# A change to a kernel

A Trainium2 kernel in raw Bass. Each change is traced through the code before it is run; then its result is given, and at the end why.

## The inputs

From the reference program:

~~~python
D_MODEL = 1024
BATCH = 1
SEQ = 512
DEPTH = 2
GRID_W = 64
CTX_LEN = 256
N_EVEN = (DEPTH + 1) // 2
N_ODD = DEPTH // 2
MLA_HEADS = 8
MLA_Q_RANK = 384
MLA_KV_RANK = 256
MLA_NOPE = 64
MLA_ROPE = 32
MLA_V = 64
MLA_QK = MLA_NOPE + MLA_ROPE
GQA_HEADS = 8
GQA_KV_HEADS = 2
GQA_DIM = 64
EVEN_SPLITS = (MLA_Q_RANK, MLA_KV_RANK, MLA_ROPE, GQA_HEADS * GQA_DIM,
               GQA_KV_HEADS * GQA_DIM, GQA_KV_HEADS * GQA_DIM)
EVEN_IN = sum(EVEN_SPLITS)
EVEN_MIX = MLA_HEADS * MLA_V + GQA_HEADS * GQA_DIM
MLSTM_HEADS = 8
MLSTM_QK = 64
MLSTM_V = 128
MLSTM_CONV = 3
MLSTM_CHUNK = 64
ODD_SPLITS = (2 * MLSTM_HEADS * MLSTM_QK, MLSTM_HEADS * MLSTM_V, MLSTM_HEADS * MLSTM_V, 4 * MLSTM_HEADS)
ODD_IN = sum(ODD_SPLITS)
D_FF = 2816
FFN_CONV = 3
Q_BLOCK = 128
ROPE_THETA = 10000.0
EPS = 1e-6
HEAD_DIM = 64
ATTN_HEADS = 8
KV_HEADS = 2
Q_PER_KV = ATTN_HEADS // KV_HEADS
ATTN_WIDTH = ATTN_HEADS * HEAD_DIM
KV_WIDTH = KV_HEADS * HEAD_DIM
WINDOW = 128
BLOCK = 128
def setup_inputs(seed=0):
    out = dict(first_inputs(seed))
    for name, value in second_inputs(seed + 1).items():
        if name != "x":
            out[name + "_2"] = value
    return out
def setup_inputs(seed=0):
    import zlib
    import numpy as np
    out = dict(_drawn_inputs(seed))
    spreads = {}
    factors = {'norm1_g': 4.199,
     'norm2_g': 2.668,
     'ffn_conv_b': 8.0,
     'mla_qa_g': 8.0,
     'mla_w_qb': 2.957,
     'mla_kva_g': 8.0,
     'mla_q_g': 8.0,
     'mla_k_g': 8.0,
     'gqa_q_g': 8.0,
     'gqa_k_g': 8.0,
     'ml_conv_b': 40.434,
     'ml_out_g': 6.998,
     'b_mod_2': 3.332,
     'g_post_2': 8.046,
     'sink_2': 24.367,
     'conv_b_2': 8.0}
    for name, (base, spread) in spreads.items():
        noise = np.random.default_rng([zlib.crc32(name.encode()), seed]).standard_normal(out[name].shape)
        drawn = base * np.exp(spread * noise) if base else spread * noise
        out[name] = __import__('jax').numpy.asarray(drawn.astype(out[name].dtype))
    for name, factor in factors.items():
        out[name] = (out[name] * factor).astype(out[name].dtype)
    return out
~~~

## The kernel

This version passes the check below. Parts that the changes do not touch are left out, as marked.

~~~python
from contextlib import ExitStack
import numpy as np
import concourse.bass as bass
from concourse import mybir
F32 = mybir.dt.float32
F32R = mybir.dt.float32r
ALU = mybir.AluOpType
AF = mybir.ActivationFunctionType
AX = mybir.AxisListType.X
P = 128
D = 1024
KD = D // P
CTX, LAT = 256, 512
TOK = CTX + LAT
HEADS = 8
# ... lines 16 to 24 left out
PARAMS = {}
# ... lines 26 to 33 left out
    PARAMS[_name] = _n
    _n += _w
NPARAM = _n
# ... lines 37 to 170 left out
def numbered():
    ph = plan()
    for a, p in zip(ph, ph[1:]):
        if p[0] == "norm" and a[0] == "jobs":
            last = a[1][3:3 + KD] if p[1]["id"] == "a1" else a[1][-KD:]
# ... lines 176 to 192 left out
        self.at, self.known, self.sems = {}, False, {}
# ... lines 194 to 201 left out
    def wait_ge(self, sem, value):
        if value > self.seen.get(id(sem), 0):
            self.eng.wait_ge(sem, value)
            self.seen[id(sem)] = value
    def own(self):
        return self.steps.sems[self.name], self.count
    def mark(self, *key):
        self.count += 1
        self.also(*key)
        return self.steps.sems[self.name], 1
# ... lines 212 to 214 left out
def build_program(nc, dram, step):
# ... lines 216 to 219 left out
    def sb(name, shape, off, dt=F32):
        return nc.alloc_sbuf_tensor_at(name, shape, dt, offset=base + int(off * kb))
# ... lines 222 to 229 left out
    T = [sb(f"T{i}", [P, TOK], 173 + 3 * i)[:, :] for i in range(6)]
    TR = sb("TR", [P, 4, LAT], 191)
    rope = {"G": (TR[:, 0, :], TR[:, 1, :]), "M": (TR[0:96, 2, :], TR[0:96, 3, :])}
    CONST = sb("CONST", [P, 7, P], 199)
    IDENT, ONES, BLK64, ROTG, ROTM, GE, LE = (CONST[:, i, :] for i in range(7))
    PAR = sb("PAR", [P, NPARAM], 202.5)
# ... lines 236 to 248 left out
    GQ = sb("GQ", [P, 4, TOK], 155)
    GK = sb("GK", [P, 1, TOK], 167)
    VG = sb("VG", [P, 6, P], 170)
    MQ = sb("MQ", [96, HEADS, TOK], 24)
    MK = sb("MK", [96, HEADS, TOK], 48)
# ... lines 254 to 264 left out
    MV = sb("MV", [P, 6, HEADS, P + 1], 124)
    OS = sb("OS", [P, KD, LAT], 148.25)
# ... lines 267 to 270 left out
    SQT = sb("SQT", [P, 4, TOK], 104)
    SK = sb("SK", [P, 1, TOK], 116)
    SV = sb("SV", [P, 6, P], 119)
    GA = sb("GA", [P, 4, TOK], 122)
    UF = sb("UF", [P, 2, TOK], 134)
    SGF = sb("SGF", [P, 2, TOK], 140)
    CV = sb("CV", [P, 2, TOK], 146)
# ... lines 278 to 284 stand in the diff
    DFC = sb("DFC", [P, 2, 2, CTX], 44)
    DFW = sb("DFW", [P, 4, P], 68)
    YB = sb("YB", [P, KD, TOK], 104)
    ring_of = dict(CQ=CQ, CKV=CKV, GQ=GQ, GK=GK, VG=VG, MQ=MQ, VM=VM, SQT=SQT, SK=SK, SV=SV, GA=GA,
                   UF=UF, SGF=SGF, CV=CV)
    pairs = [ctx.enter_context(nc.psum_tensor(f"pair{i}", [P, D], F32)) for i in range(3)]
    side = [ctx.enter_context(nc.psum_tensor(f"side{i}", [P, LAT], F32)) for i in range(2)]
# ... lines 292 to 302 left out
    for j in jobs:
        offs.append(o)
        o += P * j.k * j.m
    def par(name, i=0, p=P):
        c = PARAMS[name] + i
        return PAR[0:p, c:c + 1]
    def par2(name, p=P):
        return PAR[0:p, PARAMS[name]:PARAMS[name] + 2]
# ... lines 311 to 317 left out
    def attn_pairs(which):
        pairs_of = []
        def pair(**kw):
            kw["b"], kw["r"] = len(pairs_of) // 2, len(pairs_of) % 2
            kw["nt"] = kw["L"] // P
            kw["wide"] = kw["L"] + (kw["sink"] is not None)
            pairs_of.append(kw)
        if which == "even":
# ... lines 326 to 355 stand in the diff
        first = x["nt"] - x["nt"] // 2
        return (0, first) if half == 0 else (first, x["nt"])
    def attn_turned(c):
        return (pairs[2][:, 0:LAT], pairs[2][:, LAT:D], side[1][:, :])[c % 3]
    def attn_pt(w, x, s, half):
        a, b = attn_half(x, half)
# ... lines 362 to 364 left out
    def ln_exp(act, dst, src, dim, key):
        n = dst.shape[0]
# ... lines 367 to 378 left out
    def gate_rows(ps, tiles):
        return ps.rearrange("p (t g x) -> p t g x", t=tiles, g=4)[:, :, :, 0:4]
# ... lines 381 to 402 left out
    def gate_columns_pe(pe, take, free, part):
        take(2)
        if part == 0:
            pe.wait_ge(*step("wrows"))
            for t in range(6):
                ins = nc.tensor.transpose(pairs[2][:, t * P:t * P + P], T[4][:, t * P:t * P + P], IDENT)
            ins.then_inc(*pe.mark("wcols"))
            free[2] = [("wread",)]
        else:
            pe.wait_ge(*step("nerows"))
            for t in range(4):
                nc.tensor.transpose(pairs[2][:, t * P:t * P + P], GR[:, 0, CTX + t * P:CTX + t * P + P], IDENT)
            for t in range(4):
                ins = nc.tensor.transpose(pairs[2][:, LAT + t * P:LAT + t * P + P], T[0][:, CTX + t * P:CTX + t * P + P], IDENT)
            ins.then_inc(*pe.mark("gcols"))
            free[2] = [("neread",)]
    def mlstm_pe(pe, mm, take, free):
# ... lines 420 to 483 left out
        def scores(h):
# ... lines 485 to 493 left out
            ins.then_inc(*pe.mark("ms", h))
# ... lines 495 to 534 left out
    def gate_rows_act(act, A):
        G, nM = GR[:, 0, :], GR[:, 1, :]
        act.wait_ge(*step("edges"))
# ... lines 538 to 547 left out
    def mlstm_act(act, A):
# ... lines 549 to 571 left out
        def high(h):
            act.wait_ge(*step("hmul", h))
            nc.scalar.copy(LH[:, h, :], OS[:, h, :]).then_inc(*act.mark("hhi", h))
# ... lines 575 to 584 left out
    def gate_rows_dve(dve, V, part):
        TT, STT, TS = V.tensor_tensor, V.scalar_tensor_tensor, V.tensor_scalar
# ... lines 587 to 589 left out
        if part == 1:
# ... lines 591 to 593 left out
            STT(F, nM, 0.0, T[5], ALU.min, ALU.subtract).then_inc(*dve.mark())
            dve.wait_ge(*dve.own())
            V.tensor_tensor_scan(S2[f, :], one[f, :], F[f, :], 0.0, ALU.mult, ALU.add).then_inc(*dve.mark())
        if part == 2:
            V.tensor_tensor_scan(S2[b, CTX - 1::-1], one[b, 0:CTX], F[b, CTX - 1::-1], 0.0, ALU.mult, ALU.add).then_inc(*dve.mark())
            dve.wait_ge(*dve.own())
            V.tensor_tensor_scan(S2[b, TOK - 1:CTX - 1:-1], one[b, 0:LAT], F[b, TOK - 1:CTX - 1:-1], S2[b, 0:1], ALU.mult, ALU.add).then_inc(*dve.mark())
            dve.wait_ge(*dve.own())
            TT(G, G, S2, ALU.subtract).then_inc(*dve.mark())
# ... lines 603 to 608 left out
        if part == 4:
            dve.wait_ge(*dve.own())
            TS(nM, M, -1.0, None, ALU.mult).then_inc(*dve.mark())
            dve.wait_ge(*dve.own())
            TT(M[:, CTX:TOK], mlat, S2[:, CTX:TOK], ALU.subtract).then_inc(*dve.mark())
        if part == 5:
# ... lines 615 to 623 left out
            TS(STAT[:, 12:16], STAT[:, 0:4], -1.0, None, ALU.mult).then_inc(*dve.mark())
            TT(STAT[:, 16:20], STAT[:, 4:8], STAT[:, 0:4], ALU.subtract).then_inc(*dve.mark("edges"))
        if part == 6:
            V.memset(MV[:, :, :, P:P + 1], 1.0).then_inc(*dve.mark("vones"))
            V.tensor_copy(MBAND[:, 0, :], IDENT).then_inc(*dve.mark())
            V.tensor_copy(MBAND[:, 1:3, :], CONST[:, 5:7, :]).then_inc(*dve.mark("mband"))
# ... lines 630 to 640 left out
    def mlstm_dve(dve, V):
        TT, STT, TS = V.tensor_tensor, V.scalar_tensor_tensor, V.tensor_scalar
        dve.wait_ge(*step("rb"))
        V.tensor_copy(RB, side[1][:, 0:32]).then_inc(*dve.mark("rbread"))
        def weights(i):
# ... lines 646 to 648 left out
            for d in range(2):
                w = WC[:, 4 * d + i].unsqueeze(3).to_broadcast([P, 6, 2, 64])
                STT(key_weighted(d).rearrange("p t (s x) -> p t s x", s=2), pairs[i % 2][:, 0:TOK].rearrange("p (t s x) -> p t s x", t=6, s=2),
                    0.125, w, ALU.mult, ALU.mult).then_inc(*dve.mark("kw", i, d))
        def queries(i, d):
            dve.wait_ge(*step("ma", i, d))
            TT(QA[:, i, d, :], LQ[:, i, :], side[0][:, :], ALU.mult).then_inc(*dve.mark("qa", i, d))
        def chain(i):
            dve.wait_ge(*step("rbread"))
            for n in range(3):
                for d in range(2):
# ... lines 660 to 666 left out
                    STT(CST[:, i, to, d, :], CST[:, i, j, d, :], RB[:, c:c + 1], state_psum(d, 1 + n), ALU.mult, ALU.add).then_inc(*dve.mark("link", i, d, n))
# ... lines 668 to 678 left out
        def weigh(h):
            for d in range(2):
                dve.wait_ge(*step("ms", h))
                dve.wait_ge(*step("decay", h, d))
                STT(decay(h, d), score_psum(h).rearrange("p (c x) -> p c x", c=2), 0.125, decay(h, d), ALU.mult, ALU.mult).then_inc(*dve.mark("weighed", h, d))
        def mix(h):
# ... lines 685 to 692 left out
            STT(STAT[:, st:st + 8], STAT[:, st:st + 8], -1.0, STAT[:, st:st + 8], ALU.mult, ALU.max).then_inc(*dve.mark())
            dve.wait_ge(*dve.own())
            c = gate_col(h, 0)
            TT(den, den, NEC[:, :, c:c + 9:8].rearrange("p j d -> p d j"), ALU.max).then_inc(*dve.mark())
# ... lines 697 to 699 left out
            for j in range(4):
                hx = HX[:, h, j * P:j * P + P]
                TS(hx, out_psum(1, j)[:, 0:P], rec[:, 4 + j:5 + j], None, ALU.mult).then_inc(*dve.mark("back", h, j))
            for j in range(4):
                hx = HX[:, h, j * P:j * P + P]
                dve.wait_ge(*step("back", h, j))
                STT(hx, out_psum(0, j)[:, 0:P], rec[:, j:j + 1], hx, ALU.mult, ALU.add).then_inc(*dve.mark("mixed", h, j))
            dve.also("mixed", h)
        def scale(h):
            dve.wait_ge(*step("hrstd", h))
            m = STAT[:, 32 * (h % 2) + 16:32 * (h % 2) + 20]
            for j in range(4):
                hx = HX[:, h, j * P:j * P + P]
                TS(hx, hx, m[:, j:j + 1], None, ALU.mult).then_inc(*dve.mark())
            dve.also("hscaled", h)
        def gate(h):
            dve.wait_ge(*step("mt", h))
            STT(OS[:, h, :], side[1][:, :], par("out_g", h), OS[:, h, :], ALU.mult, ALU.mult).then_inc(*dve.mark("hmul", h))
        def low(h):
            dve.wait_ge(*step("hhi", h))
            dve.wait_ge(*step("mt", h))
            TT(LL[:, h, :], OS[:, h, :], LH[:, h, :].bitcast(F32), ALU.subtract).then_inc(*dve.mark("hmix", h))
# ... lines 722 to 735 left out
    def _(eng):
# ... lines 737 to 739 left out
        mm = nc.tensor.matmul
# ... lines 741 to 801 left out
        for p in phases:
            if p[0] == "cvec":
                pe.wait_ge(consts_loaded, 16 * 4)
            elif p[0] == "jobs":
                js = p[1]
                for stage, j in staged(js):
# ... lines 808 to 811 left out
                    if stage == 1:
# ... lines 813 to 820 left out
                        if j.kind == "qk" and "norm" in j.more:
                            sums(T[j.alt], BLK64 if j.more["norm"] == "BLK64" else ONES, TOK, j.m, ("ss", j.n), ("sq", j.n))
                            free[2] = [("rstd", j.n, "ln")]
                        if j.kind == "tokmaj":
                            take(2)
                            pe.wait_ge(*step("vrow", j.n))
                            for i in range(6):
                                ins = nc.tensor.transpose(pairs[2][:, i * P:i * P + P], vrow(j)[:, i * P:i * P + P], IDENT)
                            ins.then_inc(*pe.mark("vturn", j.n))
                            free[2] = [("vdone", j.n)]
                        if j.kind == "kh":
                            sums(T[j.alt], ONES, TOK, 96, ("ss", j.n), ("sq", j.n))
# ... lines 833 to 843 left out
            elif p[0] == "norm":
                q = p[1]
                n = TOK - q["t0"]
                sums(T[2], ONES, n, P, ("nss", q["id"]), ("nacc", q["id"]))
                free[2] = [("nrstd", q["id"], "ln")]
                state["hready"] = [("hlo", q["id"])]
            elif p[0] == "lownorm":
                for name, sqs in (("cq", 3), ("ckv", 2)):
                    take(2)
                    for k in range(sqs):
                        pe.wait_ge(*step("lsq", name, k))
                        for c in (0, 512):
                            e = min(TOK, c + 512)
                            ins = mm(pairs[2][:, c:e], ONES, T[k][:, c:e], start=k == 0, stop=k == sqs - 1, skip_group_check=True)
                    ins.then_inc(*pe.mark("lss", name))
                    free[2] = [("lrstd", name, "ln")]
            elif p[0] == "attn":
                w = p[1]
                prs = attn_pairs(w)
                pe.wait_ge(*step("ready", w))
                pe.wait_ge(*step("ready_act", w))
                for bank in (0, 1, 2, "side0", "side1"):
                    take(bank)
                if w != "even":
                    pe.wait_ge(*step("band", w))
# ... lines 869 to 890 stand in the diff
                    def free_scores(s):
                        if p:
                            pe.wait_ge(*step("exp", w, p - 1, s))
                    if x["split"]:
# ... lines 895 to 905 stand in the diff
                            sink(s)
                            last[s].then_inc(*pe.mark("s", w, p, s))
                    else:
# ... lines 909 to 915 stand in the diff
                def turn(p):
                    x = prs[p]
                    for s in range(2):
                        pe.wait_ge(*step("scaled", w, p, s))
                        for half in range(2):
                            c = 4 * p + 2 * s + half
# ... lines 922 to 924 left out
                            for i in range(a, b):
                                ins = nc.tensor.transpose(attn_turned(c)[:, (i - a) * P:(i - a) * P + P], T[2 * (p % 2) + s][:, i * P:i * P + P], IDENT)
                            ins.then_inc(*pe.mark("pt", w, c))
                def pv(b, half):
# ... lines 929 to 934 left out
                    for i in range(*attn_half(x, half)):
                        for s in range(2):
                            pt = (PTE if w == "even" else PTW)[b % 2][:, i, 2 * s:2 * s + 2, :]
                            ins = mm(out[64 * s:64 * s + 64, :], x["v"][s][i], pt, start=i == 0, stop=i == x["nt"] - 1, tile_position=(0, 64 * s))
# ... lines 939 to 958 left out
            elif p[0] == "fourier":
                l = p[1]
                t0 = 0 if l == 0 else CTX
                tiles = list(range(t0 // P, 6))
                pe.wait_ge(dft_loaded, 16 * 4 * (l + 1))
                for i in tiles:
# ... lines 965 to 967 left out
                    pe.wait_ge(*step("psum_read", fkey(l)))
# ... lines 969 to 974 left out
                for f in range(2):
# ... lines 976 to 978 left out
                    for i in tiles:
# ... lines 980 to 982 left out
                    for x, (cs, i) in enumerate(seq):
# ... lines 984 to 1009 left out
    def _(eng):
        act = Engine(eng, "act_done", step)
        A = nc.scalar.activation
        nsplit = [0]
        def split():
# ... lines 1015 to 1024 left out
        def epilogue(j, pr):
            n = TOK - j.t0
            ps = pairs[pr][:, 0:n]
# ... lines 1028 to 1036 left out
            elif j.kind == "keep":
                act.wait_ge(*step("mm", j.n))
                act.wait_ge(*act.own())
                A(ring_of[m["dst"]][:, m["at"], 0:n], ps, AF.Identity).then_inc(*act.mark("psum_read", j.n))
            elif j.kind == "silu":
                act.wait_ge(*step("mm", j.n))
                act.wait_ge(*act.own())
                A(ring_of[m["dst"]][:, m["at"], 0:n], ps, AF.Silu).then_inc(*act.mark("psum_read", j.n))
            elif j.kind == "krope":
# ... lines 1046 to 1049 left out
                A(KR[0:96, :], pairs[pr][0:96, 0:TOK], AF.Copy, scale=1.0).then_inc(*act.mark("psum_read", j.n))
            elif j.kind == "tokmaj":
# ... lines 1052 to 1055 left out
                act.also("psum_read", j.n)
                if m["dst"] == "MV" and m["at"] == 7:
                    gate_rows_act(act, A)
            elif j.kind == "qk":
# ... lines 1060 to 1065 left out
                else:
                    act.wait_ge(*act.own())
                    A(ring_of[m["dst"]][:, m["at"], 0:n], ps, AF.Copy, scale=m["scale"]).then_inc(*act.mark("psum_read", j.n))
# ... lines 1069 to 1074 left out
            elif j.kind == "gate":
                act.wait_ge(*step("mm", j.n))
                i = m["i"]
                if (j.layer, i) != (0, 0):
                    act.wait_ge(*step("val", *prev_val(j, 2)))
                act.wait_ge(*act.own())
                A(T[i % 2][:, 0:n], ps, AF.Identity, scale=par("ffn_w", (j.layer * 3 + 1) * FT + i), bias=par("ffn_b", j.layer * FT + i)).then_inc(*act.mark("cmid", j.n))
            elif j.kind == "val":
# ... lines 1083 to 1091 stand in the diff
                if i >= 2:
                    act.wait_ge(*step("mlsilu", i - 2))
                act.wait_ge(*act.own())
                A(T[i % 2][:, 0:n], ps, AF.Identity, scale=par("ml_w", KD + i), bias=par("ml_b", i)).then_inc(*act.mark("cmid", j.n))
                if i >= 1:
                    mlsilu(i - 1)
            elif j.kind == "osig":
# ... lines 1099 to 1107 stand in the diff
                rows = pairs[pr][:, 0:TOK]
                if r == 0:
                    act.wait_ge(*act.own())
                    A(GR[:, 0, :], rows, AF.Identity, bias=par("gate_i")).then_inc(*act.mark("psum_read", j.n))
                else:
                    act.wait_ge(*act.own())
                    A(GR[:, 1, :], rows, AF.Identity, bias=par("gate_f")).then_inc(*act.mark("psum_read", j.n))
                    act.wait_ge(*act.own())
                    A(T[5], GR[:, 1, :], AF.Abs).then_inc(*act.mark())
                    act.wait_ge(*act.own())
                    A(T[5], T[5], AF.Exp, scale=-1.0).then_inc(*act.mark())
                    act.wait_ge(*act.own())
                    A(T[5], T[5], AF.Ln, bias=1.0).then_inc(*act.mark("softplus"))
            elif j.kind == "gc":
# ... lines 1122 to 1130 stand in the diff
                act.wait_ge(*act.own())
                A(YB[:, i, 0:n], ps, AF.Copy, scale=1.0).then_inc(*act.mark())
                if i >= 2:
                    act.wait_ge(*step("pacc", j.layer, i - 2))
                act.wait_ge(*act.own())
                A(T[i % 2][:, 0:n], ps, AF.Square).then_inc(*act.mark("psum_read", j.n))
# ... lines 1137 to 1142 left out
        def mlsilu(i):
            act.wait_ge(*step("mlconv", i))
            if i < 4:
                act.wait_ge(*act.own())
                A(LQ[:, i, :], T[i % 2][:, 0:LAT], AF.Silu).then_inc(*act.mark("mlsilu", i))
            else:
                act.wait_ge(*act.own())
                A(LK[:, i - 4, :], T[i % 2], AF.Silu).then_inc(*act.mark("mlsilu", i))
        act.wait_ge(consts_loaded, 16 * 4)
        uses = [0]
        for pi, p in enumerate(phases):
# ... lines 1154 to 1156 left out
            if p[0] == "cvec":
                act.wait_ge(*act.own())
                A(CVF[:].rearrange("p b k s -> p (b k s)"), PAR[:, 0:4 * KD], AF.Silu).then_inc(*act.mark("csilu"))
                act.wait_ge(*step("eps"))
                nc.scalar.preload_act_table_set(LN_EXP)
                for _ in range(AHEAD):
                    split()
            elif p[0] == "jobs":
                js = p[1]
                for stage, j in staged(js):
                    if stage == 0:
                        split()
# ... lines 1169 to 1219 left out
            elif p[0] == "attn":
# ... lines 1221 to 1246 left out
                def out(b):
                    x = prs[2 * b]
                    j, qt = x["out"]
# ... lines 1250 to 1252 left out
                    if x["split"]:
                        nc.scalar.copy(HH[:, 4 + j:6 + j, qt * P:qt * P + P], attn_out().rearrange("p (r t) -> p r t", t=P)).then_inc(*act.mark("ohi", w, b))
                    else:
                        A(OTF[:, j, qt * P:qt * P + 2 * P], attn_out(), AF.Copy, scale=1.0).then_inc(*act.mark("oread", w, b))
# ... lines 1257 to 1273 left out
            elif p[0] == "fourier":
                l = p[1]
                t0 = 0 if l == 0 else CTX
                tiles = list(range(t0 // P, 6))
# ... lines 1278 to 1320 left out
    def _(eng):
        dve = Engine(eng, "dve_done", step)
        V = nc.vector
        TT, STT, TS = V.tensor_tensor, V.scalar_tensor_tensor, V.tensor_scalar
        nsplit = [0]
        uses = [0]
        def split():
# ... lines 1328 to 1336 left out
            TT(WL[:, j.n % NRING, 0:c], RAW[:, j.n % NRING, 0:c], WH[:, j.n % NRING, 0:c].bitcast(F32), ALU.subtract).then_inc(*dve.mark("lo", j.n))
# ... lines 1338 to 1343 left out
        def taps(dst, ps, t0, w0, w2, key):
            for a, b in conv_halves(t0):
                dve.wait_ge(*dve.own())
                STT(dst[:, a + 1:b], ps[:, a:b - 1], w0, dst[:, a + 1:b], ALU.mult, ALU.add).then_inc(*dve.mark())
                dve.wait_ge(*dve.own())
                STT(dst[:, a:b - 1], ps[:, a + 1:b], w2, dst[:, a:b - 1], ALU.mult, ALU.add).then_inc(*dve.mark())
            dve.also(*key)
        def epilogue(j, pr):
            n = TOK - j.t0
            ps = pairs[pr][:, 0:n]
            m = j.more
            if j.kind == "krope":
                dve.wait_ge(*step("psum_read", j.n))
                dve.wait_ge(*dve.own())
                TS(KR[0:96, :], KR[0:96, :], par("mk_g", p=96), None, ALU.mult).then_inc(*dve.mark("scaled", j.n))
# ... lines 1359 to 1367 left out
            elif j.kind == "val":
                i = m["i"]
                dve.wait_ge(*step("silu", j.n))
# ... lines 1371 to 1374 left out
                TT(T[2 + i % 2][:, 0:n], T[i % 2][:, 0:n], ps, ALU.mult).then_inc(*dve.mark("val", j.layer, i))
                dve.also("psum_read", j.n)
            elif j.kind == "addx":
                dve.wait_ge(*step("mm", j.n))
                for s, a, b in segs(j.t0):
                    x = X[:, m["col"], j.t0 + a:j.t0 + b]
                    dve.wait_ge(*dve.own())
                    STT(x, pairs[pr][:, a:b], modv(m["blk"], m["gate"] + m["col"], s), x, ALU.mult, ALU.add).then_inc(*dve.mark())
# ... lines 1383 to 1388 left out
            elif j.kind == "cc":
                i, l = m["at"], m["l"]
                dve.wait_ge(*step("mm", j.n))
                dve.wait_ge(*step("psum_read", j.n - 2))
                dve.wait_ge(*dve.own())
                TT(CV[:, i, 0:n], CV[:, i, 0:n], ps, ALU.mult).then_inc(*dve.mark("psum_read", j.n))
                w = [par("sc_w", (l * 3 + t) * 2 + i) for t in range(3)]
                dve.wait_ge(*dve.own())
                TS(Y[:, i, 0:n], CV[:, i, 0:n], w[1], par("sc_b", l * 2 + i), ALU.mult, ALU.add).then_inc(*dve.mark())
                taps(Y[:, i, :], CV[:, i, :], j.t0, w[0], w[2], ("yconv", l, i))
            elif j.kind == "bc":
                dve.wait_ge(*step("mm", j.n))
                dve.wait_ge(*dve.own())
                TT(Y[:, m["at"], 0:n], Y[:, m["at"], 0:n], ps, ALU.mult).then_inc(*dve.mark("psum_read", j.n))
                dve.also("ymul", j.layer, m["at"])
            elif j.kind == "gc":
                dve.wait_ge(*step("psum_read", j.n))
                dve.wait_ge(*dve.own())
                TT(Y[:, m["at"], 0:n], Y[:, m["at"], 0:n], T[m["at"]][:, 0:n], ALU.mult).then_inc(*dve.mark("ydone", j.layer, m["at"]))
            elif j.kind == "yout":
                i = m["col"]
                dve.wait_ge(*step("psum_read", j.n))
# ... lines 1411 to 1413 left out
                else:
                    dve.wait_ge(*dve.own())
                    TT(T[2][:, 0:n], T[2][:, 0:n], T[i % 2][:, 0:n], ALU.add).then_inc(*dve.mark("pacc", j.layer, i))
                if i == KD - 1:
                    dve.also("pacc", j.layer)
        def accumulate(q, k):
            n = TOK - q["t0"]
            dve.wait_ge(*step("nsq", q["id"], k))
            if k:
                dve.wait_ge(*dve.own())
                TT(T[2][:, 0:n], T[2][:, 0:n], T[k % 2][:, 0:n], ALU.add).then_inc(*dve.mark("nacc", q["id"], k))
            if k == KD - 1:
                dve.also("nacc", q["id"])
        def scale_stage(j):
            m = j.more
            if j.kind == "ada":
# ... lines 1430 to 1433 left out
                for s in range(2):
                    dve.wait_ge(*dve.own())
                    TT(MOD[:, c + s:c + 8:2], pairs[2][:, s:8:2], PAR[:, b + 4 * g:b + 4 * g + 4], ALU.add).then_inc(*dve.mark())
# ... lines 1437 to 1446 left out
            if j.kind == "qk" and "norm" in m:
# ... lines 1448 to 1451 left out
                STT(ring_of[m["dst"]][0:j.m, m["at"], :], pairs[pr][0:j.m, 0:TOK], g, R[0:j.m, :], ALU.mult, ALU.mult).then_inc(*dve.mark("scaled", j.n))
                dve.also("psum_read", j.n)
            elif j.kind == "kh":
# ... lines 1455 to 1457 left out
                STT(MK[0:64, m["at"], :], pairs[pr][0:64, 0:TOK], par("mk_g", p=64), R[0:64, :], ALU.mult, ALU.mult).then_inc(*dve.mark("psum_read", j.n))
                dve.wait_ge(*dve.own())
                TT(MK[64:96, m["at"], :], KR[64:96, :], R[64:96, :], ALU.mult).then_inc(*dve.mark("kready", j.n))
        def rope_stage(j):
# ... lines 1462 to 1470 left out
            TT(x, x, cos[0:rows, :], ALU.mult).then_inc(*dve.mark())
            t = (RT_MQ if j.more.get("dst") == "MQ" else T[4][:, 0:LAT] if j.src == "w_in_2" else RT_GQ)[0:rows, :]
            dve.wait_ge(*dve.own())
            TT(t, side[0][0:rows, :], sin[0:rows, :], ALU.mult).then_inc(*dve.mark("rotread", j.n))
            dve.wait_ge(*dve.own())
            TT(x, x, t, ALU.add).then_inc(*dve.mark("roped", j.n))
        dve.wait_ge(consts_loaded, 16 * 4)
        for pi, p in enumerate(phases):
# ... lines 1479 to 1481 left out
            if p[0] == "cvec":
# ... lines 1483 to 1487 left out
                for name, dim in (("mq_g", 96), ("gq_g", 64)):
                    dve.wait_ge(*dve.own())
                    TS(par(name), par(name), float(dim ** -0.5), None, ALU.mult).then_inc(*dve.mark())
                dve.also("xready", "a1")
            elif p[0] == "jobs":
                js = p[1]
                for stage, j in staged(js):
                    if stage == 0:
# ... lines 1496 to 1498 left out
                        if summed(j) or j.kind == "tokmaj":
                            side_jobs = [x for x in js[:i] if x.alt == j.alt and (summed(x) or x.kind == "tokmaj")]
                            last = side_jobs[-1] if side_jobs else None
                            step.at[("sqfree", j.n)] = step.at.get(("ss" if summed(last) else "vturn", last.n), ("dve_done", 0)) if last else ("dve_done", 0)
                            step.at[("ssfree", j.n)] = step.at[("sqfree", j.n)]
                            side_jobs = [x for x in side_jobs if summed(x)]
                            last = side_jobs[-1] if side_jobs else None
                            step.at[("rfree", j.n)] = step.at.get(("kready" if last.kind == "kh" else "scaled", last.n), ("dve_done", 0)) if last else ("dve_done", 0)
# ... lines 1507 to 1526 left out
            elif p[0] == "norm":
# ... lines 1528 to 1532 left out
                g = PAR[:, PARAMS[q["g"]] + q["gl"] * KD:PARAMS[q["g"]] + (q["gl"] + 1) * KD]
                for s in range(2):
                    c = modcol(q["blk"]) + 2 * q["scale"] + s
                    dve.wait_ge(*dve.own())
                    STT(AB[:, s, :], MOD[:, c:c + 2 * KD - 1:2], 1.0, g, ALU.add, ALU.mult).then_inc(*dve.mark())
                dve.wait_ge(*step("nrstd", q["id"]))
                def lo(k):
# ... lines 1540 to 1543 left out
                    for s, a, b in segs(t0):
                        dve.wait_ge(*dve.own())
                        STT(HL[:, k, t0 + a:t0 + b], t[:, a:b], modv(q["blk"], q["shift"] + k, s), HH[:, k, t0 + a:t0 + b].bitcast(F32), ALU.add, ALU.subtract).then_inc(*dve.mark("hlo", q["id"], k))
                for k in range(KD):
# ... lines 1548 to 1550 left out
                    for s, a, b in segs(t0):
                        dve.wait_ge(*dve.own())
                        STT(t[:, a:b], X[:, k, t0 + a:t0 + b], AB[:, s, k:k + 1], T[3][:, a:b], ALU.mult, ALU.mult).then_inc(*dve.mark("nmul", q["id"], k))
# ... lines 1554 to 1557 left out
            elif p[0] == "lownorm":
                r = 0
                for name, src, g, at in (("cq", CQ, "qa_g", 0), ("ckv", CKV, "kva_g", 3)):
                    dve.also("lowr", name)
                    dve.wait_ge(*step("lrstd", name))
                    for k in range(src.shape[1]):
                        dve.wait_ge(*dve.own())
                        STT(src[:, k, :], src[:, k, :], par(g, k), T[3], ALU.mult, ALU.mult).then_inc(*dve.mark())
                        dve.wait_ge(*dve.own())
                        V.tensor_copy(DH[:, at + k, :], src[:, k, :]).then_inc(*dve.mark())
                        dve.wait_ge(*dve.own())
                        TT(DL[:, at + k, :], src[:, k, :], DH[:, at + k, :].bitcast(F32), ALU.subtract).then_inc(*dve.mark("low", at + k))
            elif p[0] == "attn":
                w = p[1]
# ... lines 1572 to 1578 stand in the diff
                    m, nm = [STAT[:, st + 4 * h + s:st + 4 * h + s + 1] for h in range(2)], STAT[:, st + 2 + s:st + 3 + s]
                    if x["wide"] > 512:
                        dve.wait_ge(*step("s", w, p, s, 0))
                        V.tensor_reduce(m[0], pairs[s][:, 0:512], AX, ALU.max).then_inc(*dve.mark())
                        dve.wait_ge(*step("s", w, p, s))
                        V.tensor_reduce(m[1], pairs[s][:, 512:x["wide"]], AX, ALU.max).then_inc(*dve.mark())
                        dve.wait_ge(*dve.own())
                        TS(nm, m[0], m[1], -1.0, ALU.max, ALU.mult).then_inc(*dve.mark("nmax", w, p, s))
                    else:
                        dve.wait_ge(*step("s", w, p, s))
                        V.tensor_reduce(m[0], pairs[s][:, 0:x["wide"]], AX, ALU.max).then_inc(*dve.mark())
                        dve.wait_ge(*dve.own())
                        TS(nm, m[0], -1.0, None, ALU.mult).then_inc(*dve.mark("nmax", w, p, s))
# ... lines 1592 to 1599 left out
                def scale(p, s):
                    x = prs[p]
                    st = 12 * (p % 4)
                    l, t = STAT[:, st + 6 + s:st + 7 + s], T[2 * (p % 2) + s][:, 0:x["L"]]
# ... lines 1604 to 1606 left out
                    TS(t, t, STAT[:, st + 10 + s:st + 11 + s], None, ALU.mult).then_inc(*dve.mark("scaled", w, p, s))
                def out(b):
                    x = prs[2 * b]
                    j, qt = x["out"]
                    got = attn_out().rearrange("p (r t) -> p r t", t=P)
                    if w != "even":
                        t0 = 0 if w == "win0" else CTX
                        cols = slice(qt * P - t0, qt * P - t0 + P)
                        dve.wait_ge(*step("pv", w, b))
                        TT(OSG[:, j:j + 2, cols], got, GA[:, j:j + 2, cols], ALU.mult).then_inc(*dve.mark("oread", w, b))
                    elif x["split"]:
                        cols = slice(qt * P, qt * P + P)
                        dve.wait_ge(*step("ohi", w, b))
                        TT(HL[:, 4 + j:6 + j, cols], got, HH[:, 4 + j:6 + j, cols].bitcast(F32), ALU.subtract).then_inc(*dve.mark("oread", w, b))
# ... lines 1621 to 1645 left out
            elif p[0] == "fourier":
# ... lines 1647 to 1650 left out
                for f in range(2):
# ... lines 1652 to 1655 left out
                    TT(UF[:, f, 0:n], pairs[pr][:, 0:n], SGF[:, f, 0:n], ALU.mult).then_inc(*dve.mark("fwread", l, f))
            elif p[0] == "merge":
# ... lines 1658 to 1660 left out
                for i, src in enumerate((Y[:, 0, :], Y[:, 1, :], UF[:, 0, :], UF[:, 1, :])):
                    dve.wait_ge(*step("mhi", l, i))
                    TT(HL[:, 4 + i, t0:TOK], src[:, 0:n], HH[:, 4 + i, t0:TOK].bitcast(F32), ALU.subtract).then_inc(*dve.mark("merged", l, 4 + i))
            elif p[0] == "post":
# ... lines 1665 to 1668 left out
                for s in range(2):
                    c = modcol(2 + l) + 2 * 16 + s
                    dve.wait_ge(*dve.own())
                    TT(AB[:, s, :], MOD[:, c:c + 2 * KD - 1:2], g, ALU.mult).then_inc(*dve.mark())
                dve.wait_ge(*step("prstd", l))
                for k in range(KD):
                    for s, a, b in segs(t0):
                        dve.wait_ge(*dve.own())
                        STT(YB[:, k, a:b], YB[:, k, a:b], AB[:, s, k:k + 1], T[3][:, a:b], ALU.mult, ALU.mult).then_inc(*dve.mark())
                    dve.wait_ge(*dve.own())
                    TT(X[:, k, t0:TOK], X[:, k, t0:TOK], YB[:, k, 0:n], ALU.add).then_inc(*dve.mark("xfin", l, k))
# ... lines 1680 to 1687 left out
    def _(eng):
        pool = Engine(eng, "pool_done", step)
        for p in phases:
            if p[0] == "norm":
                q = p[1]
                t0 = q["t0"]
                for k in POOL_LO:
# ... lines 1695 to 1697 left out
                    nc.gpsimd.tensor_tensor(HL[:, k, t0:TOK], t[:, 0:TOK - t0], HH[:, k, t0:TOK].bitcast(F32), ALU.subtract).then_inc(*pool.mark("hlo", q["id"], k))
            elif p[0] == "attn":
                w = p[1]
                prs = attn_pairs(w)
                if w == "even":
                    last = max(i for i, x in enumerate(prs) if not x["split"])
                    pool.wait_ge(*step("s", w, last, 1))
                    pool.wait_ge(*step("oread", w, prs[last]["b"]))
                    for k in range(4):
                        nc.gpsimd.tensor_copy(HH[:, k, :], OTF[:, k, :]).then_inc(*pool.mark())
                        pool.wait_ge(*pool.own())
                        nc.gpsimd.tensor_tensor(HL[:, k, :], OTF[:, k, :], HH[:, k, :].bitcast(F32), ALU.subtract).then_inc(*pool.mark("attended", k))
                else:
# ... lines 1711 to 1715 left out
                    for k in range(4):
                        nc.gpsimd.tensor_copy(HH[:, k, t0:TOK], OSG[:, k, 0:n]).then_inc(*pool.mark())
                        pool.wait_ge(*pool.own())
                        nc.gpsimd.tensor_tensor(HL[:, k, t0:TOK], OSG[:, k, 0:n], HH[:, k, t0:TOK].bitcast(F32), ALU.subtract).then_inc(*pool.mark("merged", l, k))
            elif p[0] == "jobs":
                for j in p[1]:
                    if j.kind == "val":
# ... lines 1723 to 1727 left out
                        nc.gpsimd.tensor_tensor(DL[:, at, 0:n], T[2 + i % 2][:, 0:n], DH[:, at, 0:n].bitcast(F32), ALU.subtract).then_inc(*pool.mark("hidr", j.layer, i))
                        pool.also("hid", j.layer, j.more["g"], at)
    @block.sync
    def _(eng):
        sp = Engine(eng, "sp", step)
        eng.dma_start(PAR[:], dram["params"]).then_inc(consts_loaded, 16)
        eng.dma_start(CONST[:], dram["consts"]).then_inc(consts_loaded, 16)
# ... lines 1735 to 1862 left out
~~~

## The check

Each version is built for the chip and then run in the instruction-level simulator with its race detector on. The run must end, and the outputs must be finite and agree with the reference within bounds. A version can fail by a data race, a semaphore race, a deadlock, NaN or inf, wrong values, a read of memory that it has not written, or a refusal by the build. The simulator fills memory that was never written with NaN and refuses most reads of bytes that still belong to an earlier tile.

## Change 1, to the kernel above

~~~diff
--- before.py
+++ after.py
@@ -278,7 +278,9 @@
     Y = sb("Y", [P, 2, TOK], 152)
     PTW = [sb(f"PTW{i}", [P, 5, 4, P], 24 + 24 * i) for i in range(2)]
     OSG = sb("OSG", [P, 4, TOK], 158)
-    BAND = sb("BAND", [P, 3, P], 188, F32R)
+    BAND = sb("BAND", [P, 4, P], 188, F32R)
+    SINKR = sb("SINKR", [P, 4, 2 * HEADS + 2], 190, F32R)
+    SINKF = sb("SINKF", [P, 4, 2 * HEADS + 2], 190.5)
     FV = sb("FV", [P, 6, 512], 104)
     FTT = sb("FTT", [P, 2, TOK], 116)
     DFL = [sb(f"DFL{i}", [P, 4, LAT], 36 + 24 * i) for i in range(2)]
@@ -326,30 +328,36 @@
             for hp in range(HEADS // 2):
                 for qt in range(6):
                     L = CTX if qt < 2 else TOK
-                    pair(q=[MQ[:, 2 * hp + s, qt * P:qt * P + P] for s in range(2)], L=L, masks=[], sink=None, split=False,
-                         k=[(0, [MK[:, 2 * hp + s, 0:L] for s in range(2)])], out=(hp, qt),
+                    pair(q=[MQ[:, 2 * hp + s, qt * P:qt * P + P] for s in range(2)], L=L, mask=None, sink=None, split=False,
+                         k=[(0, L, [MK[:, 2 * hp + s, 0:L] for s in range(2)])], out=(hp, qt),
                          v=[[VM[:, i, (2 * hp + s) * 64:(2 * hp + s) * 64 + 64] for i in range(L // P)] for s in range(2)])
             for qt in range(6):
                 L = CTX if qt < 2 else TOK
                 for j in range(4):
-                    pair(q=[GQ[64 * s:64 * s + 64, j, qt * P:qt * P + P] for s in range(2)], L=L, masks=[], sink=None, split=True,
-                         k=[(0, [GK[64 * s:64 * s + 64, 0, 0:L] for s in range(2)])], out=(j, qt),
+                    pair(q=[GQ[64 * s:64 * s + 64, j, qt * P:qt * P + P] for s in range(2)], L=L, mask=None, sink=None, split=True,
+                         k=[(0, L, [GK[64 * s:64 * s + 64, 0, 0:L] for s in range(2)])], out=(j, qt),
                          v=[[VG[:, i, 64 * s:64 * s + 64] for i in range(L // P)] for s in range(2)])
         else:
             l = int(which[3])
             t0 = 0 if l == 0 else CTX
             for qt in range(t0 // P, 6):
-                near = [i for i in (qt - 1, qt, qt + 1) if 2 <= i < 6] if qt >= 2 else []
-                masks = [(CTX + n * P, 1 if i < qt else 2) for n, i in enumerate(near) if i != qt]
-                tiles = [0, 1] + near
-                ks = [(0, [SK[64 * s:64 * s + 64, 0, 0:CTX] for s in range(2)])]
-                if near:
-                    ks.append((CTX, [SK[64 * s:64 * s + 64, 0, near[0] * P:near[-1] * P + P] for s in range(2)]))
+                beside = [i for i in (qt - 1, qt + 1) if 2 <= i < 6] if qt >= 2 else []
+                own = [qt] if qt >= 2 else []
+                tiles = beside + [0, 1] + own
+                n = len(beside) * P
+                ks, mask = [], None
+                if own:
+                    first = [1 if i < qt else 2 for i in beside]
+                    mask = BAND[:, first[0]:first[-1] + 1, :]
+                    ks.append((0, n, [SK[64 * s:64 * s + 64, 0, beside[0] * P:beside[-1] * P + P].rearrange("p (t x) -> p t x", x=P)[:, 0::2, :] for s in range(2)]))
+                ks.append((n, CTX, [SK[64 * s:64 * s + 64, 0, 0:CTX] for s in range(2)]))
+                if own:
+                    ks.append((n + CTX, P, [SK[64 * s:64 * s + 64, 0, qt * P:qt * P + P] for s in range(2)]))
                 for j in range(4):
-                    c = PARAMS["sink"] + l * HEADS + j
-                    sinks = [PAR[0:1, c + 4 * s:c + 4 * s + 1] for s in range(2)]
+                    c = l * HEADS + j
+                    sinks = [SINKR[0:3, 3, c + 4 * s:c + 4 * s + 2] for s in range(2)]
                     pair(q=[SQT[64 * s:64 * s + 64, j, qt * P - t0:qt * P - t0 + P] for s in range(2)], k=ks, L=len(tiles) * P,
-                         masks=masks, sink=sinks, split=True, out=(j, qt),
+                         mask=mask, sink=sinks, split=True, out=(j, qt),
                          v=[[SV[:, i, 64 * s:64 * s + 64] for i in tiles] for s in range(2)])
         return pairs_of
     def attn_half(x, half):
@@ -869,22 +877,19 @@
                 def scores(p):
                     x = prs[p]
                     pieces = []
-                    for c0, k in x["k"]:
-                        n = k[0].shape[-1]
-                        edges = {512 - c0} | {e - c0 for m in x["masks"] for e in (m[0], m[0] + P)}
-                        cuts = sorted(c for c in edges if 0 < c < n)
-                        for a, b in zip([0] + cuts, cuts + [n]):
-                            pieces.append((c0 + a, c0 + b, [t[:, a:b] for t in k]))
+                    for c0, n, k in x["k"]:
+                        for a, b in ((c0, min(512, c0 + n)), (max(512, c0), c0 + n)):
+                            if a < b:
+                                whole = b - a == n
+                                pieces.append((a, b, k if whole else [t[:, a - c0:b - c0] for t in k]))
                     last = [None, None]
-                    def piece(s, a, b, k, ms):
+                    def piece(s, a, b, k, masked):
                         pos = (64 * s, 0) if x["split"] else (0, 0)
-                        last[s] = mm(pairs[s][:, a:b], x["q"][s], k[s], start=True, stop=not ms, tile_position=pos)
-                    def mask(s, ms):
-                        for c, m in ms:
-                            last[s] = mm(pairs[s][:, c:c + P], BAND[:, 0, :], BAND[:, m, :], start=False, stop=True)
+                        last[s] = mm(pairs[s][:, a:b], x["q"][s], k[s], start=True, stop=not masked, tile_position=pos)
+                        return pairs[s][:, a:b]
                     def sink(s):
                         if x["sink"] is not None:
-                            last[s] = mm(pairs[s][:, x["L"]:x["wide"]], ONES[0:1, :], x["sink"][s], start=True, stop=True)
+                            last[s] = mm(pairs[s][:, x["L"]:x["L"] + 2], BAND[0:3, 3, :], x["sink"][s], start=True, stop=True)
                     def first_bank(s, b):
                         if b == 512:
                             last[s].then_inc(*pe.mark("s", w, p, s, 0))
@@ -895,11 +900,11 @@
                         free_scores(0)
                         free_scores(1)
                         for a, b, k in pieces:
-                            ms = [m for m in x["masks"] if a <= m[0] < b]
-                            piece(0, a, b, k, ms)
-                            piece(1, a, b, k, ms)
+                            masked = a == 0 and x["mask"] is not None
+                            scored = [piece(s, a, b, k, masked) for s in range(2)]
                             for s in range(2):
-                                mask(s, ms)
+                                if masked:
+                                    last[s] = mm(scored[s], BAND[:, 0, :], x["mask"], start=False, stop=True)
                                 if x["wide"] > 512:
                                     first_bank(s, b)
                         for s in range(2):
@@ -909,7 +914,7 @@
                         for s in range(2):
                             free_scores(s)
                             for a, b, k in pieces:
-                                piece(s, a, b, k, [])
+                                piece(s, a, b, k, False)
                                 if x["wide"] > 512:
                                     first_bank(s, b)
                             last[s].then_inc(*pe.mark("s", w, p, s))
@@ -1083,9 +1088,9 @@
                 i = m["i"]
                 act.wait_ge(*step("conv", j.layer, i))
                 act.wait_ge(*act.own())
+                A(T[i % 2][:, 0:n], T[i % 2][:, 0:n], AF.Silu).then_inc(*act.mark("silu", j.n))
                 if i == FT - 1:
                     nc.scalar.preload_act_table_set(LN_EXP)
-                A(T[i % 2][:, 0:n], T[i % 2][:, 0:n], AF.Silu).then_inc(*act.mark("silu", j.n))
             elif j.kind == "mlqk":
                 i = m["i"]
                 act.wait_ge(*step("mm", j.n))
@@ -1099,9 +1104,9 @@
                 i = m["i"]
                 act.wait_ge(*step("mm", j.n))
                 act.wait_ge(*act.own())
+                A(OS[:, i, :], ps, AF.Sigmoid).then_inc(*act.mark("psum_read", j.n))
                 if i == KD - 1:
                     nc.scalar.preload_act_table_set(LN_EXP)
-                A(OS[:, i, :], ps, AF.Sigmoid).then_inc(*act.mark("psum_read", j.n))
             elif j.kind == "gates":
                 act.wait_ge(*step("mm", j.n))
                 r = m["which"]
@@ -1122,9 +1127,9 @@
                 act.wait_ge(*step("mm", j.n))
                 act.wait_ge(*step("ymul", j.layer, m["at"]))
                 act.wait_ge(*act.own())
+                A(T[m["at"]][:, 0:n], ps, AF.Silu).then_inc(*act.mark("psum_read", j.n))
                 if m["at"] == 1:
                     nc.scalar.preload_act_table_set(LN_EXP)
-                A(T[m["at"]][:, 0:n], ps, AF.Silu).then_inc(*act.mark("psum_read", j.n))
             elif j.kind == "yout":
                 act.wait_ge(*step("mm", j.n))
                 i = m["col"]
@@ -1572,7 +1577,24 @@
                 prs = attn_pairs(w)
                 if w != "even":
                     V.tensor_copy(BAND[:, 0, :], IDENT).then_inc(*dve.mark())
-                    V.tensor_copy(BAND[:, 1:3, :], CONST[:, 5:7, :]).then_inc(*dve.mark("band", w))
+                    V.tensor_copy(BAND[:, 1:3, :], CONST[:, 5:7, :]).then_inc(*dve.mark())
+                    V.tensor_copy(BAND[:, 3, :], ONES).then_inc(*dve.mark())
+                    c = PARAMS["sink"]
+                    left = PAR[:, c:c + 2 * HEADS]
+                    for n in range(2):
+                        V.tensor_copy(SINKR[:, n, 0:2 * HEADS], left).then_inc(*dve.mark())
+                        dve.wait_ge(*dve.own())
+                        TT(SINKF[:, n, 0:2 * HEADS], left, SINKR[:, n, 0:2 * HEADS].bitcast(F32), ALU.subtract).then_inc(*dve.mark())
+                        left = SINKF[:, n, 0:2 * HEADS]
+                        if n == 0:
+                            TS(SINKF[:, 2, 0:2 * HEADS], SINKR[:, 0, 0:2 * HEADS].bitcast(F32), IDENT[:, 0:1], None, ALU.mult).then_inc(*dve.mark())
+                        dve.wait_ge(*dve.own())
+                    STT(SINKF[:, 3, 0:2 * HEADS], SINKR[:, 1, 0:2 * HEADS].bitcast(F32), IDENT[:, 1:2], SINKF[:, 2, 0:2 * HEADS], ALU.mult, ALU.add).then_inc(*dve.mark())
+                    dve.wait_ge(*dve.own())
+                    V.memset(SINKF[:, 3, 2 * HEADS:2 * HEADS + 2], 0.0).then_inc(*dve.mark())
+                    STT(SINKR[:, 3, 0:2 * HEADS], SINKF[:, 1, 0:2 * HEADS], IDENT[:, 2:3], SINKF[:, 3, 0:2 * HEADS], ALU.mult, ALU.add).then_inc(*dve.mark())
+                    dve.wait_ge(*dve.own())
+                    V.tensor_copy(SINKR[:, 3, 2 * HEADS:2 * HEADS + 2], SINKF[:, 3, 2 * HEADS:2 * HEADS + 2]).then_inc(*dve.mark("band", w))
                 def negmax(p, s):
                     x = prs[p]
                     st = 12 * (p % 4)
~~~

### Trace

1. Hunks in order.
 - Allocations: `BAND` grows to 4 slabs at 188, and `SINKR` and `SINKF` are new at 190 and 190.5.
 - `attn_pairs`: `masks` becomes `mask`, keys carry a length, window tile order becomes beside, context, own, and sinks come from `SINKR`.
 - `scores`: pieces are cut only at column 512, one mask matmul covers columns 0:n, and the sink matmul has K=3 and two columns. It touches `pairs[0]` and `pairs[1]`.
 - The unsplit branch passes `False`.
 - Three ScalarE epilogues put the table preload after their ACTIVATE.
 - VectorE gains a prologue that builds `BAND[:,3]`, `SINKF` and `SINKR`, and `("band", w)` moves to its last instruction.

2. Space. `BAND` is 4·128·4 = 2048 bytes, so it covers 188 to 190. `SINKR` is 4·18·4 = 288 bytes, ending at 190.28. `SINKF` ends at 190.78. `TR` starts at 191. `T[5]` is at 173+15 = 188 and runs to 191, so all three lie inside `T[5]`. They do not overlap one another.

3. Are the extra bytes of `T[5]` (columns 384 to 711) still in use when VectorE writes them? Old `BAND` already covered columns 0 to 383 at this same point. Printed PE reads of such tiles, among them `sums` (through the `ss` mark) and the `vturn` transposes, mark their last instruction, so order with the low columns is order with the high ones. In window attention the printed users are `T[2 * (p % 2) + s]`, which are T[0] to T[3]. Later writers of `T[5]` follow waits in left-out lines. The new last reader, the sink matmul, precedes the final transposes and PV on PE, whose matmuls complete in program order.

4. Window keys, layer 0, qt=0: `beside=[]`, `own=[]`, n=0, tiles [0,1], ks=(0,256), L=256. One piece, (0,256), with `whole` true and mask None. The sink goes to 256:258 and wide=257, so the second column is not read by `negmax`.

5. qt=2: beside=[3], n=128, tiles [3,0,1,2], mask=`BAND[:,2:3,:]`. ks are (0,128), (128,256), (384,128), and pieces are (0,128), (128,384), (384,512). L=512, and the sink at 512:514 opens the second bank. `first_bank` fires at b=512, after the mask, so `("s",w,p,s,0)` covers bank 0.

6. qt=3: beside=[2,4], n=256. The key slice covers tiles 2 to 4, and `[:, 0::2, :]` keeps tiles 2 and 4. The mask is `BAND[:,1:3,:]`: GE beside tile 2, LE beside tile 4, the same choice as the old `1 if i < qt else 2`. Pieces are (0,256), (256,512), (512,640). No piece crosses the 2 KiB bank. The sink goes to 640:642. qt=5 gives beside=[4] and mask slab 1.

7. Do probabilities still meet their values? Column block i carries `tiles[i]`, and `v` is built as `[... for i in tiles]` from the same list. The transposes and PV index i over `nt` = 2, 4 or 5. The permutation is consistent, and softmax does not depend on column order.

8. Is a three-dimensional moving operand into a flat output a new form? `mm(scored[s], BAND[:, 0, :], x["mask"])` has 2·128 moving elements for 256 outputs. PV already feeds `pt` as `[:, i, 2 * s:2 * s + 2, :]`, again 2×128. The element count agrees in both new uses, and it is at most 512.

9. Accumulation bits. Score (0,n) has start=True, stop=False; the mask into the same bytes has start=False. Between them only the other head's piece runs, in `pairs[1]`. The Trainium skill's PSUM page says a first matmul clears the bits of the whole bank. The next start in that bank, (n,...), comes after the mask has added, so the bits cleared later matter to nobody.

10. Row tiles: at qt=3, s=1, the piece (512,640) runs at row position 64, and the sink runs on partitions 0 to 2 into the same bank of `pairs[1]`. The PSUM page warns that different row tiles must not write one bank at once. Formerly a full-height mask matmul sat between them here, because the last tile was masked. Now only `sink(0)` lies between, itself at row tile 0. Is that a new class of overlap? At layer 0, qt<2, the old code put an unmasked piece at row 64 and then the K=1 sink at 256 in the same bank, and it passed the simulator. That leaves a doubt about the chip, though no printed line shows the check objecting to it now.

11. Sink build, each read traced. n=0: the copy writes `SINKR[:,0]`, own wait, `SINKF[:,0]` = sink − hi, and `SINKF[:,2]` = hi·IDENT[:,0:1]; own wait. n=1: the copy writes `SINKR[:,1]` from `SINKF[:,0]`, wait, `SINKF[:,1]` = the remainder, wait. The STT then writes `SINKF[:,3,0:16]` from waited operands; wait. Memset of 16:18 and the STT into `SINKR[:,3,0:16]` use disjoint bytes. Another wait closes the memset before the final copy of 16:18. Every same-engine dependency has its wait.

12. Rows 0, 1 and 2 hold high, middle and low parts. `BAND[0:3,3,:]` is ones, so the matmul sums them to the sink. Indices: c+4s is at most 8+3+4 = 15, and the slice 15:17 touches column 16, which was set to 0.0. Unwritten columns of slabs 0 to 2 are never read. Both operands are F32R with even counts, and each was produced by an instruction writing F32R.

13. Does `PAR` hold the sink on partitions 1 and 2? The old line read only `PAR[0:1]`. The DMA fills all of `PAR`, so the bytes are written, but the packing is in left-out lines. If those rows held zero, only the rounded high part would survive; unrelated values there would give a wrong correction. No printed line shows either.

14. PE waits on `step("band", w)` before any score. VectorE's queue is FIFO and the mark is its final prologue instruction, so slabs 0 to 3 and the sinks have landed. For win1 the rewrite follows win0's attention, whose outputs VectorE itself consumed through `pv` waits.

15. Even attention: L=768 gives (0,512) and (512,768), sliced from column 0 and column 512. L=256 stays whole. The first-bank mark occurs once per s, at 512.

16. Preloads: each now follows the last Silu or Sigmoid, which runs under its own set; the LN_EXP load comes behind it in ScalarE's FIFO. `then_inc` still sits on the ACTIVATE, and no wait was removed.

17. No printed line yields a failure. The riskiest new access is the sink read of `SINKR[0:3, 3, ...]` inside `T[5]`, closed by the `("band", w)` mark on the final copy and PE's wait for it. Remaining risk lies in the packing of `PAR` and the row-tile neighbours. The forecast is that the version should pass.

Verdict before the run: it passes the check (chance of passing: 83 in 100).

### Result

The version passed the check.

## Why change 1 passed

A near version failed with a data race:

~~~text
RaceCondition: Single-core race (core 0)
READ(SINKF_112) without proper synchronization with prior op WRITE(SINKF_112) which is DVE instruction #1715, but this READ is only synchronized with DVE instructions through #1714.
Prior Instruction I-21541 : DVE Memset wait:S[dve_done]>=1714 out=[dt.float32@SINKF_112_set+70:[[72, 128], [1, 2]]] mode=Const constant=0  update:S[dve_done]++1
Current Instruction I-21543 : DVE TensorCopy out=[dt.float32r@SINKR_111_set+70:[[72, 128], [1, 2]]] in=[dt.float32@SINKF_112_set+70:[[72, 128], [1, 2]]]  update:S[dve_done]++1
~~~

From that version to this one:

~~~diff
--- before.py
+++ after.py
@@ -1594,4 +1594,5 @@
                     V.memset(SINKF[:, 3, 2 * HEADS:2 * HEADS + 2], 0.0).then_inc(*dve.mark())
                     STT(SINKR[:, 3, 0:2 * HEADS], SINKF[:, 1, 0:2 * HEADS], IDENT[:, 2:3], SINKF[:, 3, 0:2 * HEADS], ALU.mult, ALU.add).then_inc(*dve.mark())
+                    dve.wait_ge(*dve.own())
                     V.tensor_copy(SINKR[:, 3, 2 * HEADS:2 * HEADS + 2], SINKF[:, 3, 2 * HEADS:2 * HEADS + 2]).then_inc(*dve.mark("band", w))
                 def negmax(p, s):
~~~

The place most easily broken is the end of the sink build on VectorE. `V.memset(SINKF[:, 3, 2 * HEADS:2 * HEADS + 2], 0.0)` writes two pad columns, an STT on other bytes follows, and `V.tensor_copy(SINKR[:, 3, 2 * HEADS:...])` reads the pad. The added `dve.wait_ge(*dve.own())` before that copy waits for the count after the STT, 1716 in the near version's numbering, and so covers the memset.

The near version lacks that line. Its message names the pair: the memset is DVE #1715, the read is ordered only through #1714, and offset +70 is 3·18+16. The 1714 comes from the memset's own wait; the STT between added none. The message's rule is that VectorE program order alone does not order a read after a write. The Trainium skill's VectorE page agrees, but reports that one intervening VectorE operation removed the stale read in the cases measured. An STT stands between here, so chip harm is doubtful (not run).

The pad only makes the two-column slice legal to read: column 16 is used at c+4s = 15 and lands in `x["L"]+1`, outside the `x["wide"]` columns that `negmax` reduces.

PE is held by `step("band", w)`, marked on that last copy. The value slices `for i in tiles` follow the new key order.

The trace in hindsight. The forecast was right. Step 11 decided it: it walks every write and read of the sink build and names the wait between memset and final copy. Step 12 adds why column 16 is needed.

Step 9 is false for head 1: "only the other head's piece runs, in `pairs[1]`". Between head 1's piece and its mask runs head 0's mask, in `pairs[0]`. The conclusion stands, since neither touches the other's banks.

Steps 3 and 13 rested on left-out lines. The pass settles, for the simulator, that the `T[5]` bytes are free and that the outputs computed with these sinks agree within bounds; it does not show the packing of `PAR` itself. The row-tile doubt of step 10 is not settled for the chip (not run).

To carry over. When a change adds a chain of small VectorE writes and reads, match each read with an own-count wait issued after its producer; an unrelated instruction in between does not satisfy the checker.
